# A change to a kernel

A Trainium2 kernel in raw Bass. Each change is traced through the code before it is run; then its result is given, and at the end why.

## The inputs

From the reference program:

~~~python
D_MODEL = 1024
BATCH = 1
SEQ = 256
DEPTH = 1
N_ATTN_HEADS = 8
HEAD_DIM = 64
D_ATTN = N_ATTN_HEADS * HEAD_DIM
ROT_DIM = HEAD_DIM // 4
ROPE_THETA = 500000.0
MOBA_BLOCK = 256
MOBA_TOPK = 3
MOBA_Q_CHUNK = 32
N_SSM_HEADS = 16
SSM_HEAD_DIM = 64
D_SSM = N_SSM_HEADS * SSM_HEAD_DIM
SSM_GROUPS = 2
SSM_HEADS_PER_GROUP = N_SSM_HEADS // SSM_GROUPS
D_STATE = 128
CONV_K = 4
SSD_CHUNK = 256
D_CONV = D_SSM + 2 * SSM_GROUPS * D_STATE
DT_MIN = 0.001
DT_MAX = 0.1
D_MIX = D_ATTN + D_SSM
D_IN_PROJ = 3 * D_ATTN + D_SSM + D_CONV + N_SSM_HEADS
SPLIT_POINTS = (D_ATTN, 2 * D_ATTN, 3 * D_ATTN, 3 * D_ATTN + D_SSM, 3 * D_ATTN + D_SSM + D_CONV)
D_FF = 2816
FFN_RESIDUAL_WEIGHT = 0.5
EPS = 1e-6
kernel_name = "hymba_moba_ssd_macaron_layer"
_drawn_inputs = setup_inputs
def setup_inputs(seed: int = 0) -> dict:
    key = jax.random.key(seed)
    ks = jax.random.split(key, 20)
    f32 = jnp.float32
    def normal(k, shape, scale):
        return jax.random.normal(k, shape, f32) * scale
    def gain(k, shape):
        return 1.0 + 0.02 * jax.random.normal(k, shape, f32)
    dt_init = jnp.exp(jax.random.uniform(ks[9], (DEPTH, N_SSM_HEADS), f32,
                                         math.log(DT_MIN), math.log(DT_MAX)))
    return {
        "x": normal(ks[0], (BATCH, SEQ, D_MODEL), 1.0),
        "ffn1_norm": gain(ks[1], (DEPTH, D_MODEL)),
        "ffn1_w1": normal(ks[2], (DEPTH, D_MODEL, D_FF), D_MODEL ** -0.5),
        "ffn1_w3": normal(ks[3], (DEPTH, D_MODEL, D_FF), D_MODEL ** -0.5),
        "ffn1_w2": normal(ks[4], (DEPTH, D_FF, D_MODEL), D_FF ** -0.5),
        "mix_norm": gain(ks[5], (DEPTH, D_MODEL)),
        "w_in": normal(ks[6], (DEPTH, D_MODEL, D_IN_PROJ), D_MODEL ** -0.5),
        "conv_w": normal(ks[7], (DEPTH, CONV_K, D_CONV), CONV_K ** -0.5),
        "conv_b": normal(ks[8], (DEPTH, D_CONV), 0.01),
        "dt_bias": dt_init + jnp.log(-jnp.expm1(-dt_init)),
        "A_log": jnp.log(jax.random.uniform(ks[10], (DEPTH, N_SSM_HEADS), f32, 1.0, 16.0)),
        "D_skip": 1.0 + 0.1 * jax.random.normal(ks[11], (DEPTH, N_SSM_HEADS), f32),
        "attn_out_norm": gain(ks[12], (DEPTH, D_ATTN)),
        "ssd_out_norm": gain(ks[13], (DEPTH, D_SSM)),
        "w_out": normal(ks[14], (DEPTH, D_MIX, D_MODEL), D_MIX ** -0.5),
        "ffn2_norm": gain(ks[15], (DEPTH, D_MODEL)),
        "ffn2_w1": normal(ks[16], (DEPTH, D_MODEL, D_FF), D_MODEL ** -0.5),
        "ffn2_w3": normal(ks[17], (DEPTH, D_MODEL, D_FF), D_MODEL ** -0.5),
        "ffn2_w2": normal(ks[18], (DEPTH, D_FF, D_MODEL), D_FF ** -0.5),
        "final_norm": gain(ks[19], (D_MODEL,)),
    }
def setup_inputs(seed=0):
    import zlib
    import numpy as np
    out = dict(_drawn_inputs(seed))
    spreads = {}
    factors = {'ffn1_norm': 4.797,
     'conv_b': 7.336,
     'attn_out_norm': 6.924,
     'ssd_out_norm': 4.88,
     'ffn2_norm': 8.0,
     'final_norm': 2.846}
    for name, (base, spread) in spreads.items():
        noise = np.random.default_rng([zlib.crc32(name.encode()), seed]).standard_normal(out[name].shape)
        drawn = base * np.exp(spread * noise) if base else spread * noise
        out[name] = jnp.asarray(drawn.astype(out[name].dtype))
    for name, factor in factors.items():
        out[name] = (out[name] * factor).astype(out[name].dtype)
    return out
~~~

## The kernel

This version passes the check below. Parts that the changes do not touch are left out, as marked.

~~~python
from contextlib import ExitStack
import numpy as np
import concourse.bass as bass
from concourse import mybir
P = 128
SEQ, D, F = 256, 1024, 2816
TT = SEQ // P
KD = D // P
HEADS, HD, ROT = 8, 64, 16
D_ATTN = HEADS * HD
SH, SP_, GROUPS = 16, 64, 2
D_SSM = SH * SP_
# ... lines 13 to 22 left out
FT = F // P
PAIR_ORDER = ((0, 0), (0, 1), (1, 0), (1, 1), (0, 2), (1, 2))
FI = FT // 2
MIX_UNIT0 = 3 * FI
# ... lines 27 to 29 left out
M_CONV, M_OUT = 4, 32
CHUNK_COL = {"q": 0, "k": D_ATTN, "v": 2 * D_ATTN, "z0": 3 * D_ATTN, "z1": 3 * D_ATTN + 512}
OUT_ROWS = (4, 5, 6, 7, 8, 9, 10, 11, 0, 1, 2, 3)
MIX_HALVES = 12 + 4 * len(CHUNKS) + 12
MIX_UNITS = MIX_HALVES // 2
MIX_HALF0 = 6 * FI
FFN_UNIT0 = (0, MIX_UNIT0 + MIX_UNITS)
FFN_HALF0 = (0, MIX_HALF0 + MIX_HALVES)
# ... lines 38 to 55 left out
def build(nc, x_in, w1s, w3s, w2s, norms, w_in, conv_w, conv_b, dt_bias, A_log, D_skip,
# ... lines 57 to 59 left out
    with ExitStack() as ctx:
# ... lines 61 to 88 left out
        gu_hi = sb("gu_hi", [P, 2, SEQ], f32r)
# ... lines 90 to 147 left out
        hT_ready = sem("hT_ready")
        gate_done = sem("gate_done")
        up_done = sem("up_done")
        down_done = sem("down_done")
        silu_ready = sem("silu_ready")
        gu_ready = sem("gu_ready")
        gu_hi_ready = sem("gu_hi_ready")
        gu_split = sem("gu_split")
        pair_used = sem("pair_used")
        pair_done = sem("pair_done")
        pair_silu_ready = sem("pair_silu_ready")
        pair_gu_ready = sem("pair_gu_ready")
        pair_T = sem("pair_T")
        pair_hi_ready = sem("pair_hi_ready")
        acc_ready = sem("acc_ready")
        dve_step = sem("dve_step")
        neg_a_ready = sem("neg_a_ready")
        conv_rows_T = sem("conv_rows_T")
        conv_p_ready = sem("conv_p_ready")
        dtT_done = sem("dtT_done")
        dtT_ready = sem("dtT_ready")
        dt_done = sem("dt_done")
        z0_first = sem("z0_first")
        dt_arg = sem("dt_arg")
        dt_exp = sem("dt_exp")
        atanh_arg = sem("atanh_arg")
        a_ready = sem("a_ready")
        cs_done = sem("cs_done")
        cs_tok_ready = sem("cs_tok_ready")
        csT_done = sem("csT_done")
        csT_ready = sem("csT_ready")
        tap_ready = sem("tap_ready")
        taps_done = sem("taps_done")
        xbc_ready = sem("xbc_ready")
        cb_done = sem("cb_done")
        cb_ready = sem("cb_ready")
        xT_done = sem("xT_done")
        x_tok_ready = sem("x_tok_ready")
        skip_ready = sem("skip_ready")
        proj_out = sem("proj_out")
        bc_done = sem("bc_done")
        decay_ready = sem("decay_ready")
        m_ready = sem("m_ready")
        y_done = sem("y_done")
        y_added = sem("y_added")
        gated = sem("gated")
        rotated = sem("rotated")
        qkT_done = sem("qkT_done")
        qkT_ready = sem("qkT_ready")
        scores_done = sem("scores_done")
        max_ready = sem("max_ready")
        probs_ready = sem("probs_ready")
        probsT_done = sem("probsT_done")
        probsT_ready = sem("probsT_ready")
        pv_done = sem("pv_done")
        out_stored = sem("out_stored")
        block = ctx.enter_context(nc.Block())
        def cols_half(t, half):
            return t.rearrange("p (k f) -> p k f", k=KD)[:, :, half * P:(half + 1) * P]
        def by_tile(t):
            return t.rearrange("p (k f) -> p k f", k=KD)
        def ffn_half(n, i, odd, kind):
# ... lines 210 to 217 stand in the diff
            src = cols_half(r, m % 2) if by_columns(m) else r[:, (m % 2) * HALF:(m % 2 + 1) * HALF]
            return MIX_HALF0 + m, (MIX_HALF0 + m) % HALF_SLOTS, src
        def ffn_load(eng, n, i, kind):
            s = (FFN_UNIT0[n] + kind) % RAW_SLOTS
            dst = raw[:, s, :]
            if kind < 2:
                src = (w1s, w3s)[kind][n].rearrange("(k p) f -> p k f", p=P)[:, :, bass.ts(i, 2 * P)]
                dst = dst.rearrange("p (k f) -> p k f", k=KD)
            else:
                src = w2s[n].rearrange("(t p) d -> p t d", p=P)[:, bass.ts(i, 2), :]
                dst = dst.rearrange("p (t d) -> p t d", t=2)
            eng.dma_start(dst, src).then_inc(raw_loaded[s], 16)
        def mix_load(eng, u):
            s = (MIX_UNIT0 + u) % RAW_SLOTS
            dst = raw[:, s, :]
            if by_columns(2 * u):
                c = 3 * D_ATTN + D_SSM + CONV_ORDER[2 * u - M_CONV] * P
                src = w_in.rearrange("(k p) f -> p k f", p=P)[:, :, c:c + 2 * P]
                dst = dst.rearrange("p (k f) -> p k f", k=KD)
            elif u < M_OUT // 2:
                c, kk = CHUNK_COL[chunk_of(2 * u)], 4 * (u % 2)
                src = w_in.rearrange("(k p) f -> p k f", p=P)[:, kk:kk + 4, c:c + 512]
                dst = dst.rearrange("p (k f) -> p k f", k=4)
            else:
                r = OUT_ROWS[2 * (u - M_OUT // 2)]
                src = w_out.rearrange("(t p) d -> p t d", p=P)[:, r:r + 2, :]
                dst = dst.rearrange("p (t d) -> p t d", t=2)
            eng.dma_start(dst, src).then_inc(raw_loaded[s], 16)
        @block.sync
        def _(sp):
            def load_x(t, c):
                cols = slice(c * 512, (c + 1) * 512)
                sp.dma_start(x[:, t, cols], x_in[t * P:(t + 1) * P, cols]).then_inc(x_loaded[2 * t + c], 16)
            load_x(0, 0)
            load_x(0, 1)
            sp.dma_start(cst[:, C_ID:C_ID + P], consts[:, C_ID:C_ID + P]).then_inc(ident_loaded, 16)
            sp.dma_start(norm_w[:, 0, :], norms[0].partition_broadcast(P)).then_inc(norm_loaded[0], 16)
            for odd, kind in PAIR_ORDER:
                if (odd, kind) == (0, 1):
                    load_x(1, 0)
                    load_x(1, 1)
                if kind < 2:
                    src = (w1s, w3s)[kind][0].rearrange("(k p) f -> p k f", p=P)[:, :, odd * P:(odd + 1) * P]
                else:
                    src = w2s[0][odd * P:(odd + 1) * P, :]
                sp.dma_start(ffn_half(0, 0, odd, kind)[2], src).then_inc(
                    raw_loaded[kind] if odd else first_loaded[kind], 16)
            sp.dma_start(cst[:, P:], consts[:, P:]).then_inc(consts_loaded, 16)
            for n in range(2):
                for kind in range(3 * n):
                    if n == 1:
                        u = MIX_UNITS - 3 + kind
                        sp.wait_ge(half_ready, MIX_HALF0 + 2 * u + 2)
                    ffn_load(sp, n, 0, kind)
                with sp.Fori(1, FI) as i:
                    for kind in range(3):
                        sp.wait_ge(half_ready, i * 6 + (FFN_HALF0[n] - 6 + 3 + kind + 1))
                        ffn_load(sp, n, i, kind)
                if n == 0:
                    for u in range(MIX_UNITS):
                        sp.wait_ge(half_ready, MIX_HALF0 - 3 + u + 1 if u < 3 else MIX_HALF0 + 2 * (u - 3) + 2)
                        mix_load(sp, u)
# ... lines 280 to 286 left out
        def _(pool):
# ... lines 288 to 331 left out
            pool.wait_ge(down_done, 6)
# ... lines 333 to 342 left out
            pool.dma_start(norm_w[:, 0, :], norms[2].partition_broadcast(P)).then_inc(norm_loaded[2], 16)
            for t in range(TT):
                rsqrt(4 + 2 * t + 2, 2 + t, D)
            pool.wait_ge(weighed, 4)
            pool.dma_start(norm_w[:, 1, :], norms[3].partition_broadcast(P)).then_inc(norm_loaded[3], 16)
            softplus()
            pool.wait_ge(transposed, 8)
            for t in range(TT):
                for j in range(2):
                    pool.wait_ge(x_tok_ready, 2 * j + t + 1)
                    pool.tensor_tensor(
                        normed[:, t, D_ATTN + j * 512:D_ATTN + (j + 1) * 512].rearrange("p (h d) -> p h d", d=SP_),
                        x_tok[:, t, j * 512:(j + 1) * 512].rearrange("p (h d) -> p h d", d=SP_),
                        skip16[:, 8 * j:8 * j + 8].unsqueeze(2).to_broadcast([P, 8, SP_]), ALU.mult).then_inc(skip_ready, 1)
            pool.wait_ge(consts_loaded, 16)
            pool.wait_ge(proj_out, 4)
            rotate(q_tok)
            pool.wait_ge(proj_out, 6)
            rotate(k_tok)
            for t in range(TT):
                rsqrt(8 + t + 1, 4 + t, 512)
            for t in range(TT):
                rsqrt(10 + t + 1, 6 + t, 512)
            for t in range(TT):
                rsqrt(12 + t + 1, 8 + t, 512)
            for n in (2, 3):
                for t in range(TT):
                    rsqrt(14 + 4 * (n - 2) + 2 * t + 2, 2 * (n % 2) + t, D)
        @block.scalar
        def _(act):
            def split_hi(slot, src, loaded, count, columns):
                act.wait_ge(loaded, count)
                dst = w_hi[:, slot, :]
                act.activation(by_tile(dst) if columns else dst, src, ACT.Copy).then_inc(hi_ready, 1)
            def ffn_hi(n, i, odd, kind):
                _, slot, src = ffn_half(n, i, odd, kind)
                u0 = FFN_UNIT0[n] + kind
                split_hi(slot, src, raw_loaded[u0 % RAW_SLOTS], i * 16 + 16 * (u0 // RAW_SLOTS + 1), kind < 2)
            def first_hi(kind):
                _, slot, src = ffn_half(0, 0, 0, kind)
                split_hi(slot, src, first_loaded[kind], 16, kind < 2)
            def mix_hi(m):
                if HALF_SLOTS <= m < MIX_HALVES:
                    act.wait_ge(half_used, m - HALF_SLOTS + 1)
                _, slot, src = mix_half(m)
                u = MIX_UNIT0 + m // 2
                split_hi(slot, src, raw_loaded[u % RAW_SLOTS], 16 * (u // RAW_SLOTS + 1), by_columns(m))
            def square_x(n, t, c):
                if n:
                    act.wait_ge(x_ready, 4 * (n - 1) + 2 * t + c + 1)
                cols, r = slice(c * 512, (c + 1) * 512), 2 * (n % 2) + t
                act.activation(z_silu[:, t, cols], x[:, t, cols], ACT.Square, scale=D ** -0.5,
                               accum_out=sumsq[:, c, r:r + 1]).then_inc(sq_ready, 1)
            def scale_right(n, t):
                act.wait_ge(weighed, 4 * (n - 1) + 2 * t + 2)
                act.wait_ge(rstd_ready, rstd_count(n) + t + 1)
                r, right = 2 * (n % 2) + t, normed[:, t, 512:1024]
                act.activation(right, right, ACT.Identity, scale=rstd[:, r:r + 1]).then_inc(scaled_right, 1)
            def hT_hi_part(count, bank_n, row, t):
                act.wait_ge(transposed, count)
                act.activation(hT_hi[:, row:row + 4, t * P:(t + 1) * P],
                               bank[:, bank_n, :].rearrange("p (k c) -> p k c", k=4), ACT.Copy).then_inc(hT_hi_ready, 1)
            def norm_hi(n, t):
                for j in range(2):
                    hT_hi_part(hT_count(n) + 2 * t + j + 1, T_BANKS[j], 4 * j, t)
            def gate(n, i, odd):
                f = looped(n, i, odd)
                act.wait_ge(gate_done, f + 1)
                act.activation(silu_g, bank[:, G_BANK, 0:SEQ], ACT.Silu).then_inc(silu_ready, 1)
                act.wait_ge(gu_ready, f + 1)
                act.activation(gu_hi[:, odd, :], gu[:, :], ACT.Copy).then_inc(gu_hi_ready, 1)
            def ffn_step(n, i, odd):
                i2, odd2 = (i, 1) if not odd else (i + 1, 0)
                ffn_hi(n, i2, odd2, 0)
                ffn_hi(n, i2, odd2, 1)
                gate(n, i, odd)
                act.wait_ge(down_done, (FT - 1) * n + 2 * i + odd)
                ffn_hi(n, i2, odd2, 2)
            def pair_silu(n, t):
                act.wait_ge(pair_done, 2 * n + t + 1)
                g = bank[:, t, :].rearrange("p (j c) -> p j c", j=2)[:, :, 0:P]
                act.activation(z_silu[:, t, 0:2 * P].rearrange("p (j c) -> p j c", j=2), g, ACT.Silu).then_inc(pair_silu_ready, 1)
            def first_pair(n):
                if n == 1:
                    pair_silu(1, 0)
                act.wait_ge(pair_used, n + 1)
                ffn_hi(n, 1, 0, 0)
                ffn_hi(n, 1, 0, 1)
                if n == 0:
                    pair_silu(0, 0)
                pair_silu(n, 1)
# ... lines 434 to 444 stand in the diff
            for c in range(2):
                act.wait_ge(x_loaded[c], 16)
                square_x(0, 0, c)
            first_hi(0)
            norm_hi(0, 0)
            for c in range(2):
                act.wait_ge(x_loaded[2 + c], 16)
# ... lines 452 to 459 stand in the diff
            act.wait_ge(params_loaded, 16 * 6)
            act.activation(wdt_hi[:, :, :], wdt[:, :, :], ACT.Copy).then_inc(wdt_hi_ready, 1)
            act.wait_ge(consts_loaded, 16)
            act.activation(ident_r[:, :], ident, ACT.Copy).then_inc(consts_r, 1)
            act.activation(mask_r[:, :], cst[:, C_MASK:C_MASK + P], ACT.Copy).then_inc(consts_r, 1)
            act.activation(select_r[:, :], cst[0:CS_ROWS, C_SEL:C_SEL + SH], ACT.Copy).then_inc(consts_r, 1)
            act.wait_ge(conv_rows_T, 1)
            act.activation(conv_p[:, :, :], bank[:, 7, 0:(TAPS + 1) * CT].rearrange("p (k c) -> p k c", c=CT),
                           ACT.Copy).then_inc(conv_p_ready, 1)
            mix_hi(0)
            mix_hi(1)
            gate(0, FI - 1, 1)
            square_x(1, 0, 0)
            square_x(1, 0, 1)
            scale_right(1, 0)
            square_x(1, 1, 0)
            norm_hi(1, 0)
            square_x(1, 1, 1)
            mix_hi(2)
            scale_right(1, 1)
            mix_hi(3)
            norm_hi(1, 1)
            mix_hi(4)
            mix_hi(5)
            def chunk_out(c, t, func, dst):
                if c == "z0" and t == 0:
                    act.wait_ge(z0_first, 1)
                else:
                    act.wait_ge(half_used, M_CHUNK[c] + 4)
                act.activation(dst[:, t, :], bank[:, chunk_bank(c) + t, :], func).then_inc(proj_out, 1)
            def first_tap(j):
                act.wait_ge(half_used, M_CONV + j + 1)
                if j == 0:
                    act.wait_ge(conv_p_ready, 1)
                if j >= 4:
                    act.wait_ge(xbc_ready, j - 3)
                c = CONV_ORDER[j]
                act.activation(conv_acc[:, j % 4, :], bank[:, conv_bank(j), 0:SEQ], ACT.Identity,
                               bias=conv_p[:, TAPS, c:c + 1], scale=conv_p[:, TAPS - 1, c:c + 1]).then_inc(tap_ready, 1)
            def conv_silu(j):
                act.wait_ge(taps_done, j + 1)
                act.activation(xbc[:, CONV_ORDER[j], :], conv_acc[:, j % 4, :], ACT.Silu).then_inc(xbc_ready, 1)
            def x_tok_out(j):
                for t in range(TT):
                    act.wait_ge(xT_done, TT * j + t + 1)
                    act.activation(x_tok[:, t, j * 512:(j + 1) * 512], bank[:, 6 + t, :], ACT.Copy).then_inc(x_tok_ready, 1)
            def decay_exp(h):
                act.wait_ge(bc_done, h + 1)
                if h >= 2:
                    act.wait_ge(m_ready, 2 * (h - 1))
                for s, (a, b) in enumerate(((0, 256), (256, 384))):
                    act.activation(decay[:, h % 2, a:b], bank[:, 4 + h % 2, a:b], ACT.Exp,
                                   bias=dts[:, 7, s, h:h + 1]).then_inc(decay_ready, 1)
            def square_mix(col, first_col, count):
                for t in range(TT):
                    act.wait_ge(gated, count + t + 1)
                    act.activation(conv_acc[:, 2 * t:2 * t + 2, :],
                                   normed[:, t, first_col:first_col + 512].rearrange("p (a b) -> p a b", a=2), ACT.Square,
                                   accum_out=sumsq[:, 0, col + t:col + t + 1]).then_inc(sq_ready, 1)
            def qkT_out(dst, bank0, count):
                for t in range(TT):
                    act.wait_ge(qkT_done, count + t + 1)
# ... lines 522 to 541 left out
            for m in range(5, MIX_HALVES):
# ... lines 543 to 603 left out
                if m == 40:
                    for kind in range(2):
                        act.wait_ge(half_used, 39 + kind)
                        ffn_hi(1, 0, 0, kind)
# ... lines 608 to 610 left out
            norm_hi(2, 0)
            for kind in range(2):
                act.wait_ge(half_used, 41 + kind)
                ffn_hi(1, 0, 1, kind)
# ... lines 615 to 617 left out
            norm_hi(2, 1)
            for odd in range(2):
                ffn_hi(1, 0, odd, 2)
            ffn_steps(1)
            gate(1, FI - 1, 1)
# ... lines 623 to 629 left out
        def _(dve):
# ... lines 631 to 635 left out
            def split_lo(half, columns):
                h, slot, src = half
                dve.wait_ge(hi_ready, h + 1)
                hi, lo = w_hi[:, slot, :].bitcast(f32), w_lo[:, slot, :]
# ... lines 640 to 642 left out
            def ffn_lo(n, i, odd, kind):
                split_lo(ffn_half(n, i, odd, kind), kind < 2)
            def mix_lo(m):
                split_lo(mix_half(m), by_columns(m))
            def update_x(n, t, c):
                dve.wait_ge(acc_ready, 4 * (n - 1) + 2 * t + c + 1)
                xs = x[:, t, c * 512:(c + 1) * 512]
                dve.scalar_tensor_tensor(xs, bank[:, 2 * t + c, :], 1.0 if n == 2 else 0.5, xs,
                                         ALU.mult, ALU.add).then_inc(x_ready, 1)
            def scale_first(t):
                if t == 0:
                    dve.wait_ge(norm_loaded[0], 16)
                dve.wait_ge(rstd_ready, t + 1)
                for c, done in enumerate((scaled_left, scaled_right)):
                    cols = slice(c * 512, (c + 1) * 512)
                    dve.scalar_tensor_tensor(normed[:, t, cols], x[:, t, cols], rstd[:, t:t + 1], norm_w[:, 0, cols],
                                             ALU.mult, ALU.mult).then_inc(done, 1)
            def weigh_x(n, t, c):
                if t + c == 0:
                    dve.wait_ge(norm_loaded[n], 16)
                dve.wait_ge(x_ready, 4 * (n - 1) + 2 * t + c + 1)
                cols = slice(c * 512, (c + 1) * 512)
                dve.tensor_tensor(normed[:, t, cols], x[:, t, cols], norm_w[:, n % 2, cols], ALU.mult).then_inc(weighed, 1)
            def scale_left(n, t):
                dve.wait_ge(weighed, 4 * (n - 1) + 2 * t + 1)
                dve.wait_ge(rstd_ready, rstd_count(n) + t + 1)
                r, left = 2 * (n % 2) + t, normed[:, t, 0:512]
                dve.tensor_scalar(left, left, rstd[:, r:r + 1], None, ALU.mult).then_inc(scaled_left, 1)
            def hT_lo_part(count, bank_n, row, t):
                dve.wait_ge(hT_hi_ready, count)
                part = slice(t * P, (t + 1) * P)
                dve.tensor_tensor(hT_lo[:, row:row + 4, part],
                                  bank[:, bank_n, :].rearrange("p (k c) -> p k c", k=4),
                                  hT_hi[:, row:row + 4, part].bitcast(f32), ALU.subtract).then_inc(hT_ready, 1)
            def norm_lo(n, t):
                for j in range(2):
                    hT_lo_part(hT_count(n) + 2 * t + j + 1, T_BANKS[j], 4 * j, t)
            def up(n, i, odd):
                f = looped(n, i, odd)
                dve.wait_ge(up_done, f + 1)
                dve.wait_ge(silu_ready, f + 1)
                dve.wait_ge(gu_split, FT * n + 2 * i + odd)
                dve.tensor_tensor(gu[:, :], bank[:, U_BANK, 0:SEQ], silu_g, ALU.mult).then_inc(gu_ready, 1)
                dve.wait_ge(gu_hi_ready, f + 1)
                dve.tensor_tensor(gu_lo[:, odd, :], gu[:, :], gu_hi[:, odd, :].bitcast(f32),
                                  ALU.subtract).then_inc(gu_split, 1)
            def ffn_step(n, i, odd):
                i2, odd2 = (i, 1) if not odd else (i + 1, 0)
                ffn_lo(n, i2, odd2, 0)
                ffn_lo(n, i2, odd2, 1)
                up(n, i, odd)
                ffn_lo(n, i2, odd2, 2)
            def pair_mul(n, t):
                dve.wait_ge(pair_silu_ready, 2 * n + t + 1)
                gu_tok, s = (v[:, t, 0:2 * P].rearrange("p (j c) -> p j c", j=2) for v in (normed, z_silu))
                u = bank[:, t, :].rearrange("p (j c) -> p j c", j=2)[:, :, P:2 * P]
                dve.tensor_tensor(gu_tok, u, s, ALU.mult).then_inc(pair_gu_ready, 1)
            def first_pair(n):
                if n == 1:
                    pair_mul(1, 0)
                ffn_lo(n, 1, 0, 0)
                ffn_lo(n, 1, 0, 1)
                if n == 0:
                    pair_mul(0, 0)
                pair_mul(n, 1)
# ... lines 708 to 717 stand in the diff
            for c in range(2):
                dve.wait_ge(x_loaded[c], 16)
            scale_first(0)
            ffn_lo(0, 0, 0, 0)
            norm_lo(0, 0)
            for c in range(2):
                dve.wait_ge(x_loaded[2 + c], 16)
            scale_first(1)
            ffn_lo(0, 0, 0, 1)
            norm_lo(0, 1)
            ffn_lo(0, 0, 1, 0)
            ffn_lo(0, 0, 1, 1)
            ffn_lo(0, 0, 0, 2)
            ffn_lo(0, 0, 1, 2)
            ffn_steps(0)
            dve.wait_ge(wdt_hi_ready, 1)
            dve.tensor_tensor(wdt_lo[:, :, :], wdt[:, :, :], wdt_hi[:, :, :].bitcast(f32),
                              ALU.subtract).then_inc(wdt_ready, 1)
            mix_lo(0)
            mix_lo(1)
            up(0, FI - 1, 1)
            update_x(1, 0, 0)
            update_x(1, 0, 1)
            weigh_x(1, 0, 0)
            weigh_x(1, 0, 1)
            update_x(1, 1, 0)
            scale_left(1, 0)
            update_x(1, 1, 1)
            norm_lo(1, 0)
            weigh_x(1, 1, 0)
            weigh_x(1, 1, 1)
            scale_left(1, 1)
            mix_lo(2)
            mix_lo(3)
            norm_lo(1, 1)
            mix_lo(4)
            mix_lo(5)
            v, ncs = (dts[:, j, :, :] for j in (0, 7))
            def softplus_argument():
                dve.wait_ge(dt_done, 1)
                step(dve.tensor_copy(v, bank[:, 6, 0:TT * SH].rearrange("p (t h) -> p t h", t=TT)))
                dve.scalar_tensor_tensor(dts[:, 1, :, :], v, -1.0, v, ALU.mult, ALU.min).then_inc(dt_arg, 1)
            def atanh_argument():
                e, w, p = (dts[:, j, :, :] for j in (2, 4, 5))
                dve.wait_ge(dt_exp, 1)
                step(dve.tensor_scalar(w, e, 2.0, None, ALU.add))
                step(dve.reciprocal(p, w))
                dve.tensor_tensor(e, e, p, ALU.mult).then_inc(atanh_arg, 1)
            def cumsum_out():
                dve.wait_ge(cs_done, 1)
                cs = bank[:, 6, 0:TT * SH].rearrange("p (t h) -> p t h", t=TT)
                dve.tensor_copy(cs_rows[:, :, 0:SH], cs).then_inc(cs_tok_ready, 1)
                dve.tensor_copy(cs_rows[:, :, 2 * SH:], cs).then_inc(cs_tok_ready, 1)
                dve.wait_ge(cs_tok_ready, 2)
                step(dve.tensor_scalar(ncs, cs_rows[:, :, 0:SH], -1.0, None, ALU.mult))
            def cumsum_T_out():
                dve.wait_ge(csT_done, 1)
                step(dve.tensor_copy(csT[:, :], bank[0:CS_ROWS, 7, 0:384]))
                lo = slice(2 * SH, CS_ROWS)
                dve.tensor_tensor(csT[lo, :], bank[lo, 7, 0:384], csT[lo, :].bitcast(f32),
                                  ALU.subtract).then_inc(csT_ready, 1)
            def conv_taps(j0):
# ... lines 780 to 827 left out
                step(dve.reduce_max(row_max[:, h, 1:2], bank[:, score_bank(h), 128:384], axis=AX.X))
                dve.tensor_scalar(row_bias[:, h, :], row_max[:, h, :], -(HD ** -0.5), None, ALU.mult).then_inc(max_ready, 1)
            def attention_out():
                dve.wait_ge(probs_ready, 2 * HEADS)
                step(dve.reciprocal(row_inv[:, :, :], row_sum[:, :, :]))
                dve.wait_ge(pv_done, HEADS)
                for t in range(TT):
                    dve.tensor_tensor(normed[:, t, 0:D_ATTN].rearrange("p (h d) -> p h d", d=HD),
                                      bank[:, 6 + t, :].rearrange("p (h d) -> p h d", d=HD),
                                      row_inv[:, t, :].unsqueeze(2).to_broadcast([P, HEADS, HD]), ALU.mult).then_inc(gated, 1)
            for m in (6, 7, 8):
                mix_lo(m)
            softplus_argument()
            for m in range(5, MIX_HALVES):
                if m in (24, 28):
                    ssd_add(m // 4 - 6)
                if m == 28:
                    for t in range(TT):
                        hT_lo_part(8 + t + 1, 4 + t, 8, t)
                if m == 24:
                    weigh(8)
                    weigh(9)
                if 29 <= m < 32:
                    score_max(2 * (m - 29))
                    score_max(2 * (m - 29) + 1)
                if m in (32, 33):
                    score_max(m - 26)
                for split in splits(m):
                    mix_lo(split)
                if m < 18 and m % 2 == 0:
                    conv_taps(m - 6)
                if m == 7:
                    atanh_argument()
                if m == 13:
                    cumsum_out()
                if m == 15:
                    cumsum_T_out()
                if 20 <= m < 28 and m != 24:
                    weigh(2 * (m - 20))
                    weigh(2 * (m - 20) + 1)
                if m == 24:
                    ssd_gate(0)
                if m == 26:
                    mix_scale(4, slice(D_ATTN, D_ATTN + 512), 4)
                if m == 29:
                    ssd_gate(1)
                if m == 32:
                    mix_scale(6, slice(D_ATTN + 512, D_MIX), 6)
                if m == 35:
                    for t in range(TT):
                        hT_lo_part(10 + t + 1, 4 + t, 0, t)
                    attention_out()
                if m == 37:
                    mix_scale(8, slice(0, D_ATTN), 8)
                if m == 39:
                    for t in range(TT):
                        hT_lo_part(12 + t + 1, 4 + t, 4, t)
                if m == 40:
                    for kind in range(2):
                        ffn_lo(1, 0, 0, kind)
            update_x(2, 0, 0)
            update_x(2, 0, 1)
            weigh_x(2, 0, 0)
            weigh_x(2, 0, 1)
            scale_left(2, 0)
            update_x(2, 1, 0)
            weigh_x(2, 1, 0)
            norm_lo(2, 0)
            ffn_lo(1, 0, 1, 0)
            update_x(2, 1, 1)
            ffn_lo(1, 0, 1, 1)
            weigh_x(2, 1, 1)
            scale_left(2, 1)
            norm_lo(2, 1)
            ffn_lo(1, 0, 0, 2)
            ffn_lo(1, 0, 1, 2)
            ffn_steps(1)
            up(1, FI - 1, 1)
            update_x(3, 0, 0)
            update_x(3, 0, 1)
            weigh_x(3, 0, 0)
            update_x(3, 1, 0)
            weigh_x(3, 0, 1)
            update_x(3, 1, 1)
            scale_left(3, 0)
            weigh_x(3, 1, 0)
            weigh_x(3, 1, 1)
            scale_left(3, 1)
        @block.tensor
        def _(pe):
            def three(dst, lhs, rhs, start, stop):
                pe.matmul(dst, lhs[0], rhs[0], start=start, stop=False, skip_group_check=True)
                pe.matmul(dst, lhs[0], rhs[1], start=False, stop=False, skip_group_check=True)
                return pe.matmul(dst, lhs[1], rhs[0], start=False, stop=stop, skip_group_check=True)
            def hT(k, part):
                return hT_hi[:, k, part], hT_lo[:, k, part]
            def w_cols(slot, k):
                return tuple(w[:, slot, k * P:(k + 1) * P] for w in (w_hi, w_lo))
            def tok(t):
                return slice(t * P, (t + 1) * P)
            def columns_product(slot, dst, part=slice(0, SEQ), tiles=range(KD)):
                for k in tiles:
                    last = three(dst[:, part], w_cols(slot, k), hT(k, part), k == 0, k == KD - 1)
                return last
            def down(n, i, odd, t, c, start, stop):
                slot = ffn_half(n, i, odd, 2)[1]
                return three(bank[:, 2 * t + c, :], (gu_hi[:, odd, tok(t)], gu_lo[:, odd, tok(t)]),
                             tuple(w[:, slot, c * 512:(c + 1) * 512] for w in (w_hi, w_lo)), start, stop)
            def down_both(n, i, odd, start):
                for t in range(TT):
                    for c in range(2):
                        last = down(n, i, odd, t, c, start, False)
                last.then_inc(down_done, 1)
            def down_waits(n, i, odd):
                pe.wait_ge(half_ready, ffn_half(n, i, odd, 2)[0] + 1)
                pe.wait_ge(gu_split, FT * n + 2 * i + odd + 1)
            def gate_or_up(n, i, odd, kind):
                dst, done, free = ((G_BANK, gate_done, silu_ready), (U_BANK, up_done, gu_ready))[kind]
                f, (h, slot, _) = looped(n, i, odd), ffn_half(n, i, odd, kind)
                pe.wait_ge(half_ready, h + 1)
                if not (isinstance(f, int) and f == 0):
                    pe.wait_ge(free, f)
                columns_product(slot, bank[:, dst, :]).then_inc(done, 1)
            def gate_up(n, i, odd):
                gate_or_up(n, i, odd, 0)
                gate_or_up(n, i, odd, 1)
            def pair_product(n, t, odd):
                s = ffn_half(n, 0, odd, 0)[1]
                dst = bank[:, t, odd * 2 * P:(odd + 1) * 2 * P].rearrange("p (w c) -> p w c", w=2)
                for k in range(KD):
                    last = three(dst, hT(k, tok(t)), tuple(w[:, s:s + 2, k * P:(k + 1) * P] for w in (w_hi, w_lo)),
                                 k == 0, k == KD - 1)
                return last
            def pair_transposes(n, t):
                pe.wait_ge(pair_gu_ready, 2 * n + t + 1)
                for j in range(2):
                    a = j * SEQ + t * P
                    last = pe.transpose(bank[:, PAIR_T_BANK, a:a + P], normed[:, t, j * P:(j + 1) * P], ident)
                last.then_inc(pair_T, 1)
            def keep_clock(count):
                for _ in range(count):
                    pe.matmul(bank[:, U_BANK, 0:P], ident, ident, start=True, stop=True)
            def ffn(n):
                if n == 0:
# ... lines 972 to 982 stand in the diff
                pair_product(n, 1, 0).then_inc(pair_used, 1)
                if n == 0:
                    pe.wait_ge(half_ready, h0 + 4)
                    pair_product(n, 0, 1).then_inc(pair_done, 1)
                pair_product(n, 1, 1).then_inc(pair_done, 1)
                pair_transposes(n, 0)
                gate_or_up(n, 1, 0, 0)
                pair_transposes(n, 1)
                gate_or_up(n, 1, 0, 1)
                down_waits(n, 0, 0)
                down_both(n, 0, 0, True)
                down_waits(n, 0, 1)
                down_both(n, 0, 1, False)
                gate_up(n, 1, 1)
                down_waits(n, 1, 0)
                down_both(n, 1, 0, False)
                with pe.Fori(2, FI - 1) as i:
                    gate_up(n, i, 0)
                    down_waits(n, i - 1, 1)
                    down_both(n, i - 1, 1, False)
                    gate_up(n, i, 1)
                    down_waits(n, i, 0)
                    down_both(n, i, 0, False)
                i = FI - 1
                if n == 0:
                    pe.wait_ge(consts_loaded, 16)
                    pe.wait_ge(params_loaded, 16 * 6)
                    pe.transpose(bank[:, 7, 0:(TAPS + 1) * CT], conv_rows[:, :],
                                 cst[0:(TAPS + 1) * CT, C_ID:C_ID + (TAPS + 1) * CT]).then_inc(conv_rows_T, 1)
                gate_up(n, i, 0)
                down_waits(n, i - 1, 1)
                down_both(n, i - 1, 1, False)
                gate_up(n, i, 1)
                down_waits(n, i, 0)
                for c in range(2):
                    down(n, i, 0, 0, c, False, False)
                down_waits(n, i, 1)
                for c in range(2):
                    down(n, i, 1, 0, c, False, True).then_inc(acc_ready, 1)
                for c in range(2):
                    last = down(n, i, 0, 1, c, False, False)
                    if c:
                        last.then_inc(down_done, 1)
                    down(n, i, 1, 1, c, False, True).then_inc(acc_ready, 1)
            def transpose_rows(t, col, bank_n):
                for k in range(4):
                    last = pe.transpose(bank[:, bank_n, k * P:(k + 1) * P],
                                        normed[:, t, col + k * P:col + (k + 1) * P], ident)
                last.then_inc(transposed, 1)
            def norm_transposes(n, t):
                for j in range(2):
                    pe.wait_ge(scaled_right if j else scaled_left, 2 * n + t + 1)
                    if t:
                        pe.wait_ge(hT_ready, hT_count(n) + j + 1)
                    transpose_rows(t, 512 * j, T_BANKS[j])
            pe.wait_ge(ident_loaded, 16)
            keep_clock(5)
            ffn(0)
            def dt_product():
                pe.wait_ge(wdt_ready, 1)
                for k in range(KD):
                    last = three(bank[0:SH, 7, 0:SEQ], (wdt_hi[:, k, :], wdt_lo[:, k, :]), hT(k, slice(0, SEQ)),
# ... lines 1045 to 1085 left out
            def chunk_part(m, t):
                b, q, slot = chunk_bank(chunk_of(m)), m % 4, mix_half(m)[1]
                for k in range(2):
                    last = three(bank[:, b + t, :], hT(2 * q + k, tok(t)),
                                 tuple(w[:, slot, k * 512:(k + 1) * 512] for w in (w_hi, w_lo)),
                                 q == 0 and k == 0, q == 3 and k == 1)
                return last
            def first_chunk():
                norm_transposes(1, 0)
                keep_clock(5)
                for t in range(TT):
                    pe.wait_ge(hT_ready, 4 + 2 * t + 2)
                    for m in range(4):
                        if t == 0 and m == 2:
                            norm_transposes(1, 1)
# ... lines 1101 to 1186 left out
            def out_part(j, t, c):
                slot = mix_half(M_OUT + j)[1]
                return three(bank[:, 2 * t + c, :], hT(mix_row(OUT_ROWS[j]), tok(t)),
                             tuple(w[:, slot, c * 512:(c + 1) * 512] for w in (w_hi, w_lo)), j == 0, j == 11)
# ... lines 1191 to 1203 left out
            def out_attention():
# ... lines 1205 to 1214 left out
                norm_transposes(2, 0)
# ... lines 1216 to 1283 left out
def looped(n, i, odd):
    return (FT - 2) * n + 2 * i + (odd - 2)
# ... lines 1286 to 1319 left out
~~~

## The check

Each version is built for the chip and then run in the instruction-level simulator with its race detector on. The run must end, and the outputs must be finite and agree with the reference within bounds. A version can fail by a data race, a semaphore race, a deadlock, NaN or inf, wrong values, a read of memory that it has not written, or a refusal by the build. The simulator fills memory that was never written with NaN and refuses most reads of bytes that still belong to an earlier tile.

## Change 1, to the kernel above

~~~diff
--- before.py
+++ after.py
@@ -210,8 +210,8 @@
             slot = 4 + odd if kind == 2 else 2 * odd + kind
             r = raw[:, (FFN_UNIT0[n] + kind) % RAW_SLOTS, :]
             src = cols_half(r, odd) if kind < 2 else r[:, odd * HALF:(odd + 1) * HALF]
-            first = isinstance(i, int) and i == 0
-            number = FFN_HALF0[n] + (slot if first else 6 * i + (3 * odd + kind))
+            first = isinstance(i, int) and i < 2
+            number = 6 * i + (FFN_HALF0[n] + (slot if first else 3 * odd + kind))
             return number, (FFN_HALF0[n] + slot) % HALF_SLOTS, src
         def mix_half(m):
             r = raw[:, (MIX_UNIT0 + m // 2) % RAW_SLOTS, :]
@@ -434,11 +434,16 @@
                 act.wait_ge(pair_T, 2 * n + 2)
                 act.activation(gu_hi[:, :, :], bank[:, PAIR_T_BANK, :].rearrange("p (j l) -> p j l", j=2),
                                ACT.Copy).then_inc(pair_hi_ready, 1)
-                act.wait_ge(down_done, (FT - 1) * n + 1)
-                ffn_hi(n, 1, 0, 2)
+                ffn_hi(n, 1, 1, 0)
+                ffn_hi(n, 1, 1, 1)
+                gate(n, 1, 0)
+                for odd in range(2):
+                    act.wait_ge(down_done, (FT - 1) * n + odd + 1)
+                    ffn_hi(n, 1, odd, 2)
             def ffn_steps(n):
                 first_pair(n)
-                with act.Fori(1, FI - 1) as i:
+                ffn_step(n, 1, 1)
+                with act.Fori(2, FI - 1) as i:
                     ffn_step(n, i, 0)
                     ffn_step(n, i, 1)
                 ffn_step(n, FI - 1, 0)
@@ -452,8 +457,8 @@
                 square_x(0, 1, c)
             first_hi(1)
             ffn_hi(0, 0, 1, 0)
+            norm_hi(0, 1)
             ffn_hi(0, 0, 1, 1)
-            norm_hi(0, 1)
             first_hi(2)
             ffn_hi(0, 0, 1, 2)
             ffn_steps(0)
@@ -708,10 +713,15 @@
                 dve.wait_ge(pair_hi_ready, n + 1)
                 dve.tensor_tensor(gu_lo[:, :, :], bank[:, PAIR_T_BANK, :].rearrange("p (j l) -> p j l", j=2),
                                   gu_hi[:, :, :].bitcast(f32), ALU.subtract).then_inc(gu_split, 2)
+                ffn_lo(n, 1, 1, 0)
+                ffn_lo(n, 1, 1, 1)
+                up(n, 1, 0)
                 ffn_lo(n, 1, 0, 2)
+                ffn_lo(n, 1, 1, 2)
             def ffn_steps(n):
                 first_pair(n)
-                with dve.Fori(1, FI - 1) as i:
+                ffn_step(n, 1, 1)
+                with dve.Fori(2, FI - 1) as i:
                     ffn_step(n, i, 0)
                     ffn_step(n, i, 1)
                 ffn_step(n, FI - 1, 0)
@@ -972,11 +982,13 @@
                     norm_transposes(0, 0)
                     keep_clock(5)
                 h0 = FFN_HALF0[n]
+                if n == 0:
+                    norm_transposes(0, 1)
                 pe.wait_ge(hT_ready, hT_count(2 * n) + 2)
                 pe.wait_ge(half_ready, h0 + 2)
                 pair_product(n, 0, 0)
-                norm_transposes(2 * n, 1)
                 if n == 1:
+                    norm_transposes(2, 1)
                     pe.wait_ge(half_ready, h0 + 4)
                     pair_product(n, 0, 1).then_inc(pair_done, 1)
                 pe.wait_ge(hT_ready, hT_count(2 * n) + 4)
~~~

### Trace

1. The hunks in order.
 - `ffn_half`: `i == 1` now takes slot order for its half number, and `6 * i` moves outside the bracket. This feeds the `hi_ready` and `half_ready` counts; the weight slot is unchanged.
 - ACT `first_pair`: `act.wait_ge(down_done, (FT - 1) * n + 1)` is removed from its place before `ffn_hi(n, 1, 0, 2)`. Now come halves (1,1,0) and (1,1,1), `gate(n, 1, 0)`, then two waits on `down_done`, each with a kind-2 half. Touches w_hi slots 2 to 5, `silu_g`, `gu_hi`.
 - ACT `ffn_steps`: `ffn_step(n, 1, 1)` is peeled, and the loop starts at 2.
 - ACT start: `norm_hi(0, 1)` moves ahead of `ffn_hi(0, 0, 1, 1)`.
 - DVE `first_pair` and `ffn_steps`: the same reordering, with `up(n, 1, 0)` inside `first_pair`. Touches `gu`, `gu_lo`, w_lo slots 2 to 5.
 - PE `ffn`: for n = 0, `norm_transposes(0, 1)` goes before the first `pair_product`; for n = 1 it stays after it.

2. Half numbers, n = 0. For i = 1 the new numbers are (0,0) 6, (0,1) 7, (1,0) 8, (1,1) 9, (0,2) 10, (1,2) 11. ACT issues `ffn_hi` for 6, 7, then 8, 9, then 10, 11. DVE issues `ffn_lo` in that order too. `ffn_step(n, 1, 1)` gives i2 = 2, odd2 = 0, kinds 0 to 2: 12, 13, 14. The first loop trip, i = 2, gives 15, 16, 17 and then 18, 19, 20. The last trip, i = 9, ends with (10,0): 60 to 62, and the tail step gives 63 to 65. All 66 numbers appear once, in order.

3. Does PE agree, given that it reaches i = 1 as an int and also as `i - 1` inside its loop? `down_waits(n, i - 1, 1)` at i = 2 takes the non-int branch: 6*1 + 3 + 2 = 11. The int branch gives 6 + slot 5 = 11. The two agree, and `down_waits(n, 1, 0)` gives 10 through the int.

4. Raw buffer reuse. `sp.wait_ge(half_ready, i * 6 + (FFN_HALF0[n] - 6 + 3 + kind + 1))` at i = 2, n = 0 waits for 10, 11, 12. Kind 0 of i = 1 is finished after numbers 6 and 8, so 10 covers it. Kind 1 (7 and 9) is covered by 11, kind 2 (10 and 11) by 12. None of those halves needs a load of i = 2, so there is no cycle. The i = 1 waits are for i = 0's halves, whose numbers are unchanged.

5. Can ACT overwrite w_hi slots 2 and 3 too early? `ffn_hi(n, 1, 1, 0)` follows `act.wait_ge(pair_T, 2 * n + 2)`. `pair_T` is raised by transposes issued after every `pair_product`, and the TensorE page of the Trainium skill states that matmuls start and complete in program order. So the readers of slots 2 and 3 are finished. DVE's w_lo writes follow `hi_ready`, hence the same point. Slots 4 and 5 are written after `down_done` reaches 1 and 2 respectively, which are `down_both(n, 0, 0, True)` and `down_both(n, 0, 1, False)`. Closed.

6. `gate(n, 1, 0)` now precedes any wait on `down_done`. It writes `gu_hi[:, odd, :]` with odd = 0. Who last reads that plane? `pair_hi_ready` marked the fill of both planes of `gu_hi` for i = 0, and `down(n, 0, 0, t, c, ...)` reads `gu_hi[:, odd, tok(t)]`, plane 0, as its stationary operand. Is that read finished before ACT writes?
 The waits in `gate` with f = `looped(0, 1, 0)` = 0 are `gate_done` >= 1 and `gu_ready` >= 1. `gate_done` comes from `gate_or_up(n, 1, 0, 0)`. `gu_ready` comes from DVE's `up`.

7. Following `gu_ready` back: `up(n, 1, 0)` waits `up_done` >= 1, `silu_ready` >= 1 and `gu_split` >= 2. `gu_split` is DVE's own increment of 2 in `first_pair`. `silu_ready` comes from ACT. `up_done` comes from `gate_or_up(n, 1, 0, 1)`. On PE the order is
 `gate_or_up(n, 1, 0, 1)`, `down_waits(n, 0, 0)`, `down_both(n, 0, 0, True)`.
 So every count that `gate` waits for rests on PE work before `down_both(n, 0, 0, True)`, and none of these waits is on its `down_done`. DVE's earlier `ffn_lo` calls concern slots 0 to 3, released before `pair_T`, so they do not carry the missing edge either.

8. Did an order exist before? The removed `act.wait_ge(down_done, (FT - 1) * n + 1)` was in `first_pair`, ahead of the loop's `ffn_step(n, 1, 0)` and so ahead of its `gate`. In the later steps the same role is kept: `ffn_step(n, 1, 1)` waits `down_done` >= 3 before the loop's `gate(n, 2, 0)`, and 3 covers `down_both(n, 1, 0, False)`. For `gate(n, 1, 1)` the wait for 2 at the end of `first_pair` covers `down_both(n, 0, 1, False)`. Only the gate of (1,0) has lost its edge.

9. Does the overlap occur in time? After `up_done` reaches 1, PE runs 4 products of three matmuls with 512 columns, 12 in all. At the roughly 216 ns per isolated warm N = 512 matmul that the TensorE page of the Trainium skill gives, that is at least about 2.6 µs even at the bf16 rate. Meanwhile DVE does one 256-column multiply and ACT one 256-column copy; both are well under a microsecond or so by the engine pages. The t = 1 products still need `gu_hi[:, 0, 128:256]` when ACT writes it. If halves 4 and 5 are ready by then, which the early order makes so, the write falls inside `down_both`. Either way no semaphore orders the two.

10. `gu_lo` has the same fault. In `up`, after `gu_hi_ready` >= 1, DVE writes `gu_lo[:, 0, :]`, which `down(n, 0, 0, ...)` reads as `lhs[1]`. `gu_split`, which PE waits on before `down_both(n, 0, 0)`, is already at 2 from `first_pair`.

11. Remaining places. `norm_transposes(0, 1)` early: it waits `scaled_left`/`scaled_right` >= 2, raised by `scale_first(1)`, which DVE reaches after `norm_lo(0, 0)`, and `hT_ready` releases each transposed bank. ACT's `norm_hi(0, 1)` needs only those transposes and comes after `ffn_hi(0, 0, 1, 0)`, whose data comes by DMA. No cycle. In `first_pair`, ACT's gate waits for DVE's `up`, which needs hi halves 8 and 9, already issued on ACT; PE reaches `gate_or_up(n, 1, 0, 1)` on halves 6 and 7. No deadlock appears. The `T_BANKS` constants are left out, and the verdict does not rest on them.

12. Weighing: numbering, raw reuse, w_hi and w_lo reuse, and progress all close. What remains is the write of `gu_hi[:, 0, :]` by ACT (and `gu_lo[:, 0, :]` by DVE) against PE's reads in `down_both(n, 0, 0, True)`, unordered in both FFNs. The race detector should report it before any wrong output is compared. The forecast is a data race in SBUF, on `gu_hi` first.

Verdict before the run: it fails with a data race (chance of passing: 4 in 100).

### Result

The version failed with a data race.

~~~text
RaceCondition: Single-core race (core 0)
WRITE(gu_hi) without proper synchronization with prior op READ(gu_hi) which is PE instruction #179, but this WRITE is only synchronized with PE instructions through #174.
Prior Instruction I-1906 :  PE Matmult out=[dt.float32@bank_set+512:[[4096, 128], [1, 512]]] in=[dt.float32r@w_lo_set+4608:[[6144, 128], [1, 512]], dt.float32r@gu_hi_set:[[512, 128], [1, 128]]] start_tensor_calc=False stop_tensor_calc=False tile_size=(128, 128) tile_position=(0, 0) 
Current Instruction I-385 : ACT Activation wait:S[gu_ready]>=1 out=[dt.float32r@gu_hi_set:[[512, 128], [1, 256]]] in=[dt.float32@gu_set:[[256, 128], [1, 256]], 0, 1, 0] func=ActivationFunctionType.Copy  update:S[gu_hi_ready]++1
~~~

## Trying a fix

Steps 6 to 8 found it: ACT I-385, released by `gu_ready` >= 1, writes `gu_hi` plane 0, while PE #179 reads it; ordering reaches only PE #174. `gate(n, 1, 0)` needs `down_done` at `(FT - 1) * n + 1` first, which also protects step 10's `gu_lo` through `gu_hi_ready`.

~~~diff
--- before.py
+++ after.py
@@ -437,4 +437,5 @@
                 ffn_hi(n, 1, 1, 0)
                 ffn_hi(n, 1, 1, 1)
+                act.wait_ge(down_done, (FT - 1) * n + 1)
                 gate(n, 1, 0)
                 for odd in range(2):
~~~

The wait puts both reads of plane 0 in `down_both(n, 0, 0, True)` before ACT's write, and DVE's `gu_lo` write follows `gu_hi_ready`. PE reaches that `down_done` with halves 6 and 7 and the earlier `gu_split`, so no cycle forms; for n = 1 the count is 22, after FFN 0's 21. The main risk is a second fault hidden in the early transposes, whose `T_BANKS` are left out. A pass is likely. Chance of passing: 88 in 100.

The patched version passed the check.

The run confirms that the wait orders ACT's writes of `gu_hi` after `down_both(n, 0, 0, True)`, in the simulator only, as the patched version was not run on a chip. It cures the fault but orders more than needed: the Silu, and with it the multiply in `up`, need not wait, so their overlap with `down_both` is given up. "both reads of plane 0" is false: eight of its twelve matmuls read `gu_hi`.

## Why change 1 failed

Engines are ordered only by semaphores, as the overview page of the Trainium skill says, so a write must wait for a count raised at or after the last read. Before the change, `act.wait_ge(down_done, (FT - 1) * n + 1)` stood ahead of this gate. The `down_done` increment sits on the last matmul of `down_both`, and matmuls complete in program order. A chip has the same hazard; whether it gives wrong values there was not run.

The trace in hindsight. Steps 6 and 7 decided it, and both hold: every count the gate waits for rests only on PE work issued before `down_both(n, 0, 0, True)`.

Step 9 is false in "at least about 2.6 µs": 12 × 216 ns is 2.6 µs, but the TensorE page says the isolated gap over-counts in a stream and gives about 131 ns at N = 512, so 12 come to about 1.6 µs at that rate. The finding does not need it.

Step 10's second fault on `gu_lo` follows from the code but was not reported. The patched version lacks it, since DVE's write follows ACT's Copy. Step 11 left `T_BANKS` open. The patched version passes with the early transposes, which settles them for the simulator.

To carry over. When a step is moved ahead of a semaphore wait, list every buffer it overwrites and check that something, such as one of its remaining waits, directly or through another engine, still orders it after the last reads and writes of each; for every buffer it reads, check the same against the last write. A wait that seems to guard only the weight slot on the next line may also guard a later write.
